# Transformer layer with dense and windowed attention, feed-forward and gated embedding stages

A Trainium2 kernel in raw Bass, and a series of changes to it. Each change is traced through the code, then its result is given.

The kernel runs in five stages over 1536 tokens: normalised input projections into `qkv`, attention, output projection, feed-forward and a gated embedding stage. In the attention stage each pair of heads is cut into 24 items: the Tensor engine forms scores and transposes probabilities, the Scalar engine takes exponentials, the Vector engine takes row maxima and low-order remainders, and Pool computes key remainders and sums of squares. Operands are split into a high and a low float32r part so that several matmuls recover the precision. Every engine runs its own instruction stream, and counted semaphores such as `s_rdy`, `t_rdy`, `t_free`, `o_done` and `o_acc` order the shared buffers and PSUM banks.

## The inputs

The reference program's inputs, by name, type and shape:

~~~text
x_prompt: float32 [1, 512, 1024]
x_sample: float32 [1, 1024, 1024]
p_prompt: float32 [1, 1, 512, 256]
p_sample: float32 [1, 1, 1024, 256]
attn_norm: float32 [1, 1024]
w_in: float32 [1, 1024, 2304]
q_norm_a: float32 [1, 64]
k_norm_a: float32 [1, 64]
rpb_b: float32 [1, 8, 15, 31]
out_norm_a: float32 [1, 512]
out_norm_b: float32 [1, 512]
w_out: float32 [1, 1024, 1024]
ffn_norm: float32 [1, 1024]
w_up: float32 [1, 1024, 5632]
conv_w: float32 [1, 3, 5632]
conv_b: float32 [1, 5632]
w_down: float32 [1, 2816, 1024]
ple_norm: float32 [1, 1024]
w_ple_gate: float32 [1, 1024, 1024]
w_ple: float32 [1, 256, 1024]
final_norm: float32 [1024]
~~~

## The kernel

This version passes the check below. Parts that the changes do not touch are left out, as marked.

~~~python
from contextlib import ExitStack
import numpy as np
import concourse.bass as bass
from concourse import mybir
F32 = mybir.dt.float32
F32R = mybir.dt.float32r
ALU = mybir.AluOpType
ACT = mybir.ActivationFunctionType
AXX = mybir.AxisListType.X
P = 128
D = 1024
KT = D // P
TP, TS = 512, 1024
T = TP + TS
GT = 512
G = T // GT
DH = 64
NPAIR_A, NPAIR_B = 4, 4
NPAIR = NPAIR_A + NPAIR_B
FF = 2816
NJ = FF // P
PLE = 256
EPS = 1e-6
GRID = 64
NA_KH, NA_KW = 8, 16
RPB_R, RPB_C = 2 * NA_KH - 1, 2 * NA_KW - 1
RPB_PAD = GRID - NA_KW
NEG = 1e30
QSCALE = 1.0 / np.sqrt(DH)
N_IN = 18
N_OUT = 8
N_FF = 3 * NJ
N_PLE = 12
# ... lines 34 to 36 left out
NW = PLE0 + N_PLE
NA_TILES = 5
ITEMS = 24
# ... lines 40 to 43 left out
def window(kind, m):
# ... lines 45 to 48 left out
    r = 2 * (t if g == 0 else 4 * (g - 1) + t)
    first = min(max(r - NA_KH // 2, 0), rows - NA_KH)
    base = 0 if g == 0 else TP
    last = min(max(r + 1 - NA_KH // 2, 0), rows - NA_KH)
    if last > first:
        return base + first * GRID, (NA_KH + 1) * GRID, "mid", 0
    return base + first * GRID, NA_KH * GRID, "edge", first - r + NA_KH - 2
def key_blocks(width):
    return [(k, min(P, width - P * k)) for k in range(-(-width // P))]
V1_AT = 6
V0_AT = ITEMS - 1
FILLS = {("V", 0): 0, ("V", 1): V1_AT + 2}
for _m in range(ITEMS):
    FILLS["T", _m] = _m + 1 + (_m > V1_AT)
NFILL = len(FILLS)
def build(nc, a):
    ctx = ExitStack()
    with ctx:
        def sem(name):
            return ctx.enter_context(nc.semaphore(name))
        base = ((nc.sbuf_base + 31) // 32) * 32
        KB = 1024
        class Region:
            def __init__(self, at):
                self.at = at
# ... lines 74 to 85 left out
        tok_r = c("tok_r", [24])
        rsum = c("rsum", [ITEMS])
        nmax = c("nmax", [ITEMS])
        rinv = c("rinv", [2, 4])
        ident = c("ident", [P])
# ... lines 91 to 98 left out
        NH = c("NH", [KT, T], F32R)
        NL = c("NL", [KT, T], F32R)
        WH = c("WH", [2, D], F32R)
        WL = c("WL", [2, D], F32R)
        raw = c("raw", [2, D])
        H0 = c.at
        H = c("H", [KT, T])
        X0 = c.at
        END = nc.sbuf_usable_end
# ... lines 108 to 123 left out
        QS = [c(f"QS{s}", [T], F32R) for s in range(2)]
        KH = [c(f"KH{s}", [T], F32R) for s in range(2)]
        KL = [c(f"KL{s}", [T], F32R) for s in range(2)]
        VT = [c(f"VT{s}", [T // P, P], F32R) for s in range(2)]
        PTH = c("PTH", [2, TS // P, 2 * P], F32R)
        PTL = c("PTL", [2, TS // P, 2 * P], F32R)
        qraw = [c(f"qraw{s}", [T]) for s in range(2)]
        kraw = [c(f"kraw{s}", [T]) for s in range(2)]
        PR = c("PR", [2, TS])
        SC = c("SC", [2, 9 * GRID])
        TR = c("TR", [14, GRID])
# ... lines 135 to 140 left out
        TE = [c(f"TE{s}", [14, GRID]) for s in range(2)]
        TM = [c(f"TM{s}", [9, GRID]) for s in range(2)]
# ... lines 143 to 153 left out
        MH = c("MH", [T], F32R)
        ML = c("ML", [T], F32R)
# ... lines 156 to 158 left out
        PH = c("PH", [2, T], F32R)
        PL = c("PL", [2, T], F32R)
        sqd = nc.alloc_sbuf_tensor_at("sqd", [P, 2, GT], F32, offset=X0 + 12 * KB)
        ps = ctx.enter_context(nc.psum_tensor("ps", [P, 8, GT], F32))
        def flat(t):
            return t.rearrange("p a b -> p (a b)")
        def at_least(eng, s, v):
            if not isinstance(v, int) or v > 0:
                eng.wait_ge(s, v)
        def cols(g, n=GT):
            return slice(g * n, (g + 1) * n)
# ... lines 170 to 194 left out
        def split_hi(act, n, slot, scaled):
            if scaled is None:
                act.wait_ge(w_ld[slot], landed(n, slot))
            else:
# ... lines 199 to 201 left out
        def split_lo(dve, n, slot):
            dve.wait_ge(w_hi, n + 1)
            nc.vector.tensor_tensor(WL[:, slot, :], raw[:, slot, :], WH[:, slot, :].bitcast(F32),
                                    ALU.subtract).then_inc(w_lo, 1)
        def three_pass(out, wh, wl, xh, xl, first, last):
            nc.tensor.matmul(out, wh, xh, start=first, stop=False)
            nc.tensor.matmul(out, wh, xl, start=False, stop=False)
            return nc.tensor.matmul(out, wl, xh, start=False, stop=last)
# ... lines 210 to 214 left out
        st_mm, st_std, st_r, st_bc, st_ok = (sem(f"st_{x}") for x in ("mm", "std", "r", "bc", "ok"))
        def rms_sums(pe, parts, bank):
            j = 0
            for acc, ones, n in parts:
                for i in range(n):
                    mm = nc.tensor.matmul(ps[:, bank, j:j + 1], acc[:, cols(i, P)], ones[:, 0:1], start=True, stop=True)
# ... lines 221 to 228 left out
        def rms_spread(pe, call, b, number, bank, free=None):
            pe.wait_ge(st_r, call)
            if free is not None:
                pe.wait_ge(st_ok, free)
            for j in range(4):
# ... lines 234 to 239 left out
        x_ld = [sem(f"x_ld{k}") for k in range(KT)]
        x_sq, x_acc, x_hi, x_lo = (sem(f"x_{x}") for x in ("sq", "acc", "hi", "lo"))
        p_rdy = sem("p_rdy")
        a_ev, b_ev = sem("a_ev"), sem("b_ev")
        q_sq, q_mean, q_std, q_rec, q_n, q_rot, q_part, q_fin = (
            sem(f"q_{x}") for x in ("sq", "mean", "std", "rec", "n", "rot", "part", "fin"))
        st_a, st_b = sem("st_a"), sem("st_b")
        BODIES = N_IN // 2
# ... lines 248 to 252 left out
        def signal_group(mm, g):
            mm.then_inc(p_rdy if g < 2 else w_done, 1)
        def s1_sync(sp):
# ... lines 256 to 264 left out
            for t, name in consts:
                v = t[:] if len(t.shape) == 2 else flat(t[:])
                nc.sync.dma_start(v, a[name]).then_inc(c_ld, 16)
            load_weight(sp, 1, 1, wait=False)
# ... lines 269 to 271 left out
            def body(i, head):
                load_weight(sp, i * 2 + 2, 0)
                load_weight(sp, i * 2 + 3, 1)
                first = i if head else i * 2
                second = i + NA_TILES if head else i * 2 + 1
                sp.wait_ge(q_fin if head else a_ev, (i + 1) * 3)
                nc.sync.dma_start(a["qkv"][bass.ds(first, 1)].rearrange("a p n -> p (a n)"), oa[:]).then_inc(st_a, 16)
                sp.wait_ge(b_ev, (i + 1) * 3)
                nc.sync.dma_start(a["qkv"][bass.ds(second, 1)].rearrange("a p n -> p (a n)"), ob[:]).then_inc(st_b, 16)
# ... lines 281 to 291 left out
        NCONST = 14
# ... lines 293 to 311 left out
        def s1_tensor(pe):
# ... lines 313 to 328 left out
            def rot(i, g):
                pe.wait_ge(q_n, i * 3 + g + 1)
                at_least(pe, q_part, (i * 3 + g) * 2)
                nc.tensor.matmul(ps[:, 7, :], perm[:], qn[:, g % 2, :], start=True, stop=True).then_inc(q_rot, 1)
            def body(i, first=False):
                for g in range(G):
                    if first:
                        sums(g)
                        pe.wait_ge(x_lo, KT * (g + 1))
                    main(i, g, 0)
                    if first:
                        spread(g)
                    if g == 1:
                        mean(i, 0)
                mean(i, 1)
                rot(i, 0)
                if first:
                    pe.wait_ge(st_ok, G)
                main(i, 0, 1)
                mean(i, 2)
                rot(i, 1)
                main(i, 1, 1)
                rot(i, 2)
                main(i, 2, 1)
# ... lines 353 to 408 left out
        def s1_vector(dve):
# ... lines 410 to 486 left out
            for second in range(2):
                for g in range(G):
                    out_plain(BODIES - 1, g, second)
        q_ld, k_ld, v_ld, t_ld, q_hi, k_hi, q_lo, k_lo, tab = (
            [sem(f"{x}{s}") for s in range(2)] for x in ("q_ld", "k_ld", "v_ld", "t_ld", "q_hi", "k_hi", "q_lo", "k_lo", "tab"))
        zeroed, pe_passed, dve_passed = sem("zeroed"), sem("pe_passed"), sem("dve_passed")
        s_rdy, m_done, e_done = sem("s_rdy"), sem("m_done"), sem("e_done")
        t_rdy, t_hi, t_free = ([sem(f"{x}{b}") for b in range(2)] for x in ("t_rdy", "t_hi", "t_free"))
        ri_ok, r_rdy, pv_done, o_copy, o_sum, o_done, o_sq, o_acc = (
            sem(x) for x in ("ri_ok", "r_rdy", "pv_done", "o_copy", "o_sum", "o_done", "o_sq", "o_acc"))
        O_FREE = T_FREE = ACC_FREE_O = TAB_FREE = 1
        TBANK, PVBANK, RBANK = 4, 6, 7
        QROW = {"A": lambda i: (i, 4, 5), "B": lambda i: (i * 3 + 6, i * 3 + 7, i * 3 + 8)}
        def probs(m, w):
            return PR[:, m % 2, 0:w]
        def score_bank(m, w):
            return flat(ps[:, 2 * (m % 2):2 * (m % 2) + 2, :])[:, 0:w]
        def split_blocks(w):
            b = key_blocks(w)
            h = len(b) // 2
            return [b[:h] + b[2 * h:], b[h:2 * h]]
        def places(w):
            b0, b1 = split_blocks(w)
            return sorted((kb, kn, n) for n, (kb, kn) in enumerate(b0 + b1))
        def fills(p, name):
            return p * NFILL + FILLS[name] + 1
        def turned_dst(t, m, w, b):
            n0 = len(split_blocks(w)[0])
            n = len(split_blocks(w)[b])
            return t[:, (m // 2) % 2, n0 * b:n0 * b + n, cols(m % 2, P)]
        def turned_src(b, n):
            return ps[:, TBANK + b, 0:n * P].rearrange("p (a c) -> p a c", c=P)
        def value_src(b):
            return ps[:, TBANK + b, 0:6 * DH].rearrange("p (a c) -> p a c", c=DH)
        def every_pair(eng, step):
            def steps(kind, p, i, ms, before, after):
                for m in ms:
                    step(kind, p, i, m, before, after)
            steps("A", 0, 0, range(2), None, "A")
            for kind, p0, n, then in (("A", 0, NPAIR_A, "B"), ("B", NPAIR_A, NPAIR_B, None)):
                with eng.Fori(0, n - 1) as i:
                    steps(kind, i + p0, i, range(2, ITEMS), kind, kind)
                    steps(kind, i + (p0 + 1), i + 1, range(2), kind, kind)
                steps(kind, p0 + n - 1, n - 1, range(2, ITEMS), kind, then)
                if then:
                    steps(then, p0 + n, 0, range(2), kind, then)
            step("B", NPAIR, None, 0, "B", None)
            step("B", NPAIR, None, 1, "B", None)
        def s2_sync(sp):
            def load(kind, p, i, s, first=False):
                q, k, v = QROW[kind](i)
                rows = cols(s, DH)
                for row, dst, hi, lo, done in ((q, qraw, q_hi, q_lo, q_ld), (k, kraw, k_hi, k_lo, k_ld)):
                    if not first:
                        sp.wait_ge(lo[s], p)
                    for half in range(2):
                        src = a["qkv"][bass.ds(row, 1), rows, :].rearrange("a p n -> p (a n)")
                        nc.sync.dma_start(dst[s][cols(half, DH), :], src).then_inc(done[s], 16)
                if not first:
                    sp.wait_ge(t_rdy[1], fills(p - 1, ("V", s)))
                src = a["qkv"][bass.ds(v, 1), rows, :].rearrange("a p n -> p (a n)")
                nc.sync.dma_start(vraw[rows, :], src).then_inc(v_ld[s], 16)
                if kind == "B":
                    sp.wait_ge(tab[1 - s], i * 3 + s + TAB_FREE)
                    for half in range(2):
                        src = bass.AP(tensor=a["rpb_tensor"], offset=(i * 2 + s) * (RPB_R * RPB_C) + RPB_C * (1 - half),
                                      ap=[[1, GRID], [RPB_C, 14], [1, GRID]])
                        nc.sync.dma_start(TR[cols(half, GRID), :, :], src).then_inc(t_ld[s], 16)
            for s in range(2):
                load("A", 0, 0, s, first=True)
            with sp.Fori(1, NPAIR_A) as i:
                for s in range(2):
                    load("A", i, i, s)
            with sp.Fori(0, NPAIR_B) as i:
                for s in range(2):
                    load("B", i + NPAIR_A, i, s)
        def s2_pool(pool):
            for s, count in ((o_done, O_FREE), (o_acc, ACC_FREE_O), (t_free[0], T_FREE), (t_free[1], T_FREE),
                             (tab[0], TAB_FREE), (tab[1], TAB_FREE)):
                pool.sem_inc(s, count)
            def keys_low(p, s):
                pool.wait_ge(k_hi[s], p + 1)
                nc.gpsimd.tensor_tensor(KL[s][:], kraw[s][:], KH[s][:].bitcast(F32), ALU.subtract).then_inc(k_lo[s], 1)
                pool.wait_ge(k_lo[s], p + 1)
            keys_low(0, 0)
            for s in range(2):
                for n, (v, value) in enumerate(((TM[s][GRID:P, 0, :], NEG), (TM[s][0:GRID, NA_KH, :], NEG), (acc_o[s][:], 0.0))):
                    at_least(pool, zeroed, 3 * s + n)
                    nc.gpsimd.memset(v, value).then_inc(zeroed, 1)
            pool.wait_ge(zeroed, 6)
            def body(half, p, last=False):
                pool.wait_ge(o_acc, p * 6 + ACC_FREE_O)
                keys_low(p, 1)
                for b in range(6):
                    s, g = divmod(b, 3)
                    if b == 3 and not last:
                        pool.wait_ge(o_acc, p * 6 + b + ACC_FREE_O)
                        keys_low(p + 1, 0)
                    rows = cols(s, DH)
                    pool.wait_ge(o_done, p * 6 + b + 1 + O_FREE)
                    pool.wait_ge(o_acc, p * 6 + b + ACC_FREE_O)
                    src = H[rows, bass.ds(p, 1), cols(g)].rearrange("p a n -> p (a n)")
                    nc.gpsimd.tensor_tensor(sqo[rows, :], src, src, ALU.mult).then_inc(o_sq, 1)
                    pool.wait_ge(o_sq, p * 6 + b + 1)
                    v = acc_o[half][rows, cols(g)]
                    nc.gpsimd.tensor_tensor(v, v, sqo[rows, :], ALU.add).then_inc(o_acc, 1)
            with pool.Fori(0, NPAIR_A) as i:
                body(0, i)
            with pool.Fori(NPAIR_A, NPAIR - 1) as i:
                body(1, i)
            body(1, NPAIR - 1, last=True)
        def s2_tensor(pe):
            def values(p, s):
                pe.wait_ge(v_ld[s], (p + 1) * 16)
                for b in range(2):
                    pe.wait_ge(t_free[b], fills(p, ("V", s)) - 1 + T_FREE)
                    pe.sem_inc(pe_passed, 1)
                    for j in range(6):
                        mm = nc.tensor.transpose(ps[:, TBANK + b, cols(j, DH)], vraw[cols(s, DH), cols(6 * b + j, P)],
                                                 ident[cols(s, DH), cols(s, DH)])
                    mm.then_inc(t_rdy[b], 1)
            def scores(kind, p, m):
                s, g, t, _ = item(m)
                k0, w, _, _ = window(kind, m)
                if m % 12 == 0:
                    pe.wait_ge(q_lo[s], p + 1)
                    pe.wait_ge(k_lo[s], p + 1)
                q = QS[s][:, g * GT + t * P:g * GT + (t + 1) * P]
                for c0 in range(0, w, GT):
# ... lines 616 to 618 left out
                    mm = nc.tensor.matmul(out, q, KL[s][:, k0 + c0:k0 + c0 + n], start=False, stop=True)
                mm.then_inc(s_rdy, 1)
            def turn(kind, p, m):
                _, w, _, _ = window(kind, m)
                pe.wait_ge(e_done, p * ITEMS + m + 1)
                for b, blocks in enumerate(split_blocks(w)):
                    pe.wait_ge(t_free[b], fills(p, ("T", m)) - 1 + T_FREE)
                    for j, (kb, kn) in enumerate(blocks):
                        src = probs(m, w)[:, kb * P:kb * P + kn]
                        mm = nc.tensor.transpose(ps[0:kn, TBANK + b, cols(j, P)], src, ident[:, :])
                    mm.then_inc(t_rdy[b], 1)
            def norm_row(p, b):
                pe.wait_ge(ri_ok, p * 6 + b + 1)
                pe.wait_ge(o_done, p * 6 + b + O_FREE)
                for t in range(4):
                    mm = nc.tensor.transpose(ps[:, RBANK, cols(t, P)], rinv[:, b % 2, t:t + 1].to_broadcast([P, P]),
                                             ident[:, :])
                mm.then_inc(r_rdy, 1)
            def weigh(kind, p, b, m, queries, part=0, parts=1):
                s = b // 3
                k0, w, _, _ = window(kind, m)
                at = (m % 4) * P
                pe.wait_ge(t_free[0], fills(p, ("T", m + queries // P - 1)) + T_FREE)
                pe.wait_ge(t_free[1], fills(p, ("T", m + queries // P - 1)) + T_FREE)
                pe.wait_ge(o_done, p * 6 + b + O_FREE)
                todo = places(w)
                todo = todo[len(todo) * part // parts:len(todo) * (part + 1) // parts]
                c0 = (m % 2) * P
                for kb, kn, n in todo:
                    for x in (PTH, PTL):
                        mm = nc.tensor.matmul(ps[:, PVBANK, at:at + queries], VT[s][0:kn, k0 // P + kb, :],
                                              x[0:kn, (m // 2) % 2, n, c0:c0 + queries],
                                              start=(kb == 0 and x is PTH), stop=(part == parts - 1 and kb == todo[-1][0] and x is PTL))
                return mm
            def weigh_step(kind, p, m):
                if kind == "A":
                    first = 2 * (m // 2 - 1)
                    b = first // 4
                    mm = weigh("A", p, b, first, 2 * P, m % 2, 2)
                    if m % 4 == 1:
                        mm.then_inc(pv_done, 1)
                elif m % 2 == 0:
                    b = (m - 2) // 4
                    weigh("B", p, b, m - 2, P)
                    mm = weigh("B", p, b, m - 1, P)
                    if m % 4 == 0:
                        mm.then_inc(pv_done, 1)
            def step(kind, p, i, m, before, after):
                if i is not None:
                    if m + 2 < ITEMS:
                        pe.wait_ge(e_done if kind == "A" else m_done, p * ITEMS + m + 1)
                        scores(kind, p, m + 2)
                    elif after:
                        pe.wait_ge(e_done if kind == "A" else m_done, p * ITEMS + m + 1)
                        scores(after, p + 1, m + 2 - ITEMS)
                    turn(kind, p, m)
                    if m % 4 == 3:
                        norm_row(p, m // 4)
                if m >= 2:
                    weigh_step(kind, p, m)
                elif before:
                    weigh_step(before, p - 1, m + ITEMS)
                if m == V1_AT:
                    values(p, 1)
                if m == V0_AT and after:
                    values(p + 1, 0)
            values(0, 0)
            scores("A", 0, 0)
            scores("A", 0, 1)
            every_pair(pe, step)
        def s2_scalar(act):
            def queries(p, s):
                act.wait_ge(q_ld[s], (p + 1) * 32)
                at_least(act, s_rdy, p * ITEMS + 1 if s else p * ITEMS - 12)
                nc.scalar.activation(QS[s][:], qraw[s][:], ACT.Copy, scale=-QSCALE).then_inc(q_hi[s], 1)
            def keys(p, s):
                act.wait_ge(k_ld[s], (p + 1) * 32)
                at_least(act, s_rdy, p * ITEMS + 1 if s else p * ITEMS - 12)
                nc.scalar.activation(KH[s][:], kraw[s][:], ACT.Copy).then_inc(k_hi[s], 1)
            def values(p, s):
# ... lines 699 to 701 left out
            def exps(kind, p, m):
                _, w, _, _ = window(kind, m)
                act.wait_ge(m_done, p * ITEMS + m + 1)
                src = score_bank(m, w) if kind == "A" else SC[:, m % 2, 0:w]
                nc.scalar.activation(probs(m, w), src, ACT.Exp, bias=nmax[:, m:m + 1], scale=-1.0,
                                     accum_out=rsum[:, m:m + 1]).then_inc(e_done, 1)
            def turned(kind, p, m, b):
                _, w, _, _ = window(kind, m)
                act.wait_ge(t_rdy[b], fills(p, ("T", m)))
                nc.scalar.activation(turned_dst(PTH, m, w, b), turned_src(b, len(split_blocks(w)[b])),
                                     ACT.Copy).then_inc(t_hi[b], 1)
            def out_copy(p, b):
# ... lines 714 to 716 left out
                nc.scalar.activation(osum[cols(s, DH), :], ps[DH:P, PVBANK, :], ACT.Copy).then_inc(o_copy, 1)
            def step(kind, p, i, m, before, after):
                own = kind if m >= 2 else before
                q, n = (p, m) if m >= 2 else (p - 1, m + ITEMS)
                block_over = own and n % 4 == 1 and n >= 5
                if block_over and own == "B":
                    out_copy(q, (n - 5) // 4)
                if i is None:
                    return
                turned(kind, p, m, 0)
                turned(kind, p, m, 1)
                if m + 2 < ITEMS:
                    exps(kind, p, m + 2)
                elif after:
                    exps(after, p + 1, m + 2 - ITEMS)
                if m == V1_AT:
                    values(p, 1)
                if m == V0_AT and after:
                    values(p + 1, 0)
                if block_over and own == "A":
                    out_copy(q, (n - 5) // 4)
                if m == 2:
                    queries(p, 1)
                if m == 4:
                    keys(p, 1)
                if m == 12 and after:
                    queries(p + 1, 0)
                if m == 14 and after:
                    keys(p + 1, 0)
            queries(0, 0)
# ... lines 747 to 751 left out
        def s2_vector(dve):
            def queries_low(p, s):
                dve.wait_ge(q_hi[s], p + 1)
                v = QS[s][DH:P, :]
                nc.vector.scalar_tensor_tensor(v, qraw[s][DH:P, :], -QSCALE, v.bitcast(F32), ALU.mult,
                                               ALU.subtract).then_inc(q_lo[s], 1)
            def table(i, s):
                dve.wait_ge(t_ld[s], i * 32 + 32)
                mirrored = bass.AP(tensor=TR, offset=GRID - 1, ap=[[14 * GRID, P], [GRID, 14], [-1, GRID]])
                nc.vector.scalar_tensor_tensor(TE[s][:], mirrored, -1.0, colmask[:].unsqueeze(1).to_broadcast([P, 14, GRID]),
                                               ALU.mult, ALU.add).then_inc(tab[s], 1)
                dve.wait_ge(tab[s], i * 3 + 1 + TAB_FREE)
                nc.vector.tensor_copy(TM[s][0:GRID, 0:NA_KH, :], TE[s][0:GRID, 2:2 + NA_KH, :]).then_inc(tab[s], 1)
                nc.vector.tensor_copy(TM[s][GRID:P, 1:NA_KH + 1, :], TE[s][GRID:P, 3:3 + NA_KH, :]).then_inc(tab[s], 1)
                dve.wait_ge(tab[s], i * 3 + 3 + TAB_FREE)
            def values_low(p, s):
                for b in range(2):
                    dve.wait_ge(t_hi[b], fills(p, ("V", s)))
                    nc.vector.tensor_tensor(VT[s][:, 6 * b:6 * b + 6, DH:P], value_src(b),
                                            VT[s][:, 6 * b:6 * b + 6, 0:DH].bitcast(F32), ALU.subtract).then_inc(t_free[b], 1)
            def row_max(kind, p, m):
                s, g, t, _ = item(m)
                _, w, which, r0 = window(kind, m)
                if kind == "A":
                    dve.wait_ge(s_rdy, p * ITEMS + m + 1)
                    nc.vector.tensor_reduce(nmax[:, m:m + 1], score_bank(m, w), AXX, ALU.min).then_inc(m_done, 1)
                else:
                    dve.wait_ge(e_done, p * ITEMS + m - 1)
                    dve.wait_ge(s_rdy, p * ITEMS + m + 1)
                    dve.sem_inc(dve_passed, 1)
                    table_rows = flat((TM if which == "mid" else TE)[s][:, r0:r0 + w // GRID, :])
                    nc.vector.tensor_tensor_reduce(out=SC[:, m % 2, 0:w], in0=score_bank(m, w), in1=table_rows, scale=1.0,
                                                   scalar=3e38, op0=ALU.add, op1=ALU.min,
                                                   accum_out=nmax[:, m:m + 1]).then_inc(m_done, 1)
            def turned_low(kind, p, m, b):
                _, w, _, _ = window(kind, m)
                dve.wait_ge(t_hi[b], fills(p, ("T", m)))
                nc.vector.tensor_tensor(turned_dst(PTL, m, w, b), turned_src(b, len(split_blocks(w)[b])),
                                        turned_dst(PTH, m, w, b).bitcast(F32), ALU.subtract).then_inc(t_free[b], 1)
            def inverse(p, b):
                dve.wait_ge(e_done, p * ITEMS + 4 * b + 4)
                nc.vector.reciprocal(rinv[:, b % 2, :], rsum[:, 4 * b:4 * b + 4]).then_inc(ri_ok, 1)
            def out(p, b):
                s, g = divmod(b, 3)
                rows = cols(s, DH)
                dve.wait_ge(o_copy, p * 6 + b + 1)
                nc.vector.tensor_tensor(osum[rows, :], ps[0:DH, PVBANK, :], osum[rows, :], ALU.add).then_inc(o_sum, 1)
                dve.wait_ge(o_sum, p * 6 + b + 1)
                dve.wait_ge(r_rdy, p * 6 + b + 1)
                dst = H[rows, bass.ds(p, 1), cols(g)].rearrange("p a n -> p (a n)")
                nc.vector.tensor_tensor(dst, osum[rows, :], ps[rows, RBANK, :], ALU.mult).then_inc(o_done, 1)
            def step(kind, p, i, m, before, after):
                own = kind if m >= 2 else before
                q, n = (p, m) if m >= 2 else (p - 1, m + ITEMS)
                block_over = own and n % 4 == 1 and n >= 5
                if block_over and own == "B":
                    out(q, (n - 5) // 4)
                if i is not None:
                    if m + 2 < ITEMS:
                        row_max(kind, p, m + 2)
                    elif after:
                        row_max(after, p + 1, m + 2 - ITEMS)
                    turned_low(kind, p, m, 0)
                    turned_low(kind, p, m, 1)
                    if m % 4 == 2:
                        inverse(p, m // 4)
                    if m == V1_AT:
                        values_low(p, 1)
                    if m == V0_AT and after:
                        values_low(p + 1, 0)
                    if m == 3:
                        queries_low(p, 1)
                    if m == 13 and after:
                        queries_low(p + 1, 0)
                    if m == 7 and kind == "B":
                        table(i, 1)
                    if m == 16 and after == "B":
                        table(0 if kind == "A" else i + 1, 0)
                if block_over and own == "A":
                    out(q, (n - 5) // 4)
            dve.wait_ge(zeroed, 6)
            queries_low(0, 0)
            values_low(0, 0)
            row_max("A", 0, 0)
            row_max("A", 0, 1)
            every_pair(dve, step)
        oh_hi, oh_lo, r_free, r_t, r_s, h_up, h_sq, h_acc, acc_zero = (
            sem(x) for x in ("oh_hi", "oh_lo", "r_free", "r_t", "r_s", "h_up", "h_sq", "h_acc", "acc_zero"))
        o_rdy = sem("o_rdy")
        def s3_sync(sp):
            load_weight(sp, OUT0, 0)
            load_weight(sp, OUT0 + 1, 1)
            for k in range(KT):
                sp.wait_ge(oh_lo, (G - 1) * KT + k + 1)
                nc.sync.dma_start(H[:, k, :], a["xT"][cols(k, P), :]).then_inc(x_ld[k], 16)
            with sp.Fori(0, N_OUT // 2) as i:
                load_weight(sp, i * 2 + (OUT0 + 2), 0)
                load_weight(sp, i * 2 + (OUT0 + 3), 1)
        def s3_pool(pool):
            pool.sem_inc(h_acc, 1)
            nc.gpsimd.memset(rstd_h[:], 0.0).then_inc(acc_zero, 1)
            scale_weight(pool, OUT0, 0, 1, OUT0 + 1)
            scale_weight(pool, OUT0 + 1, 1, 1, OUT0 + 2)
            pool.wait_ge(acc_zero, 1)
            def body(i, last=False):
                for second in range(2):
                    if not last:
                        scale_weight(pool, i * 2 + (OUT0 + 2 + second), second, 1, None)
                    for g in range(G):
                        c = i * 6 + (3 * second + g)
                        pool.wait_ge(h_sq, c + 1)
                        pool.wait_ge(h_acc, c + 1)
                        nc.gpsimd.tensor_tensor(rstd_h[:, cols(g)], rstd_h[:, cols(g)], sqh[:, (3 * second + g) % 2, :],
                                                ALU.add).then_inc(h_acc, 1)
# ... lines 866 to 870 left out
        def s3_tensor(pe):
            rms_sums(pe, [(acc_o[0], ones_half, 12), (acc_o[1], ones_half, 12)], 6)
            for b in range(6):
                rms_spread(pe, G + 1, b, G + b + 1, 7 - b % 2, G + b - 1 if b > 1 else None)
            def body(i, first=False):
                for second in range(2):
                    n = i * 2 + (OUT0 + second)
                    pe.wait_ge(w_lo, n + 1)
                    for g in range(G):
                        c = i * 6 + (3 * second + g)
                        if first and second == 0:
                            pe.wait_ge(oh_lo, KT * (g + 1))
                        at_least(pe, r_free, (c - G) * 2 + 2)
                        project(ps[:, 2 * g, :], second, g, range(KT // 2))
                        mm = project(ps[:, 2 * g + 1, :], second, g, range(KT // 2, KT))
                        mm.then_inc(o_rdy if g < 2 else w_done, 1)
# ... lines 887 to 901 left out
            def body(i):
                for second in range(2):
                    n = i * 2 + (OUT0 + second)
                    split_hi(act, n + 1, 1 - second, n + 2)
                    for g in range(G):
                        c = i * 6 + (3 * second + g)
                        act.wait_ge(h_up, c + 1)
                        at_least(act, h_acc, c)
                        src = H[:, bass.ds(i * 2 + second, 1), cols(g)].rearrange("p a n -> p (a n)")
                        nc.scalar.activation(sqh[:, (3 * second + g) % 2, :], src, ACT.Square).then_inc(h_sq, 1)
# ... lines 912 to 914 left out
        def s3_vector(dve):
# ... lines 916 to 922 left out
            dve.wait_ge(st_ok, G + 6)
            def body(i, first=False):
                for second in range(2):
                    n = i * 2 + (OUT0 + second)
                    split_lo(dve, n + 1, 1 - second)
                    for g in range(G):
                        c = i * 6 + (3 * second + g)
                        if g < 2:
                            dve.wait_ge(o_rdy, i * 4 + (2 * second + g + 1))
                        else:
                            dve.wait_ge(w_done, n + 1)
                        for half in range(2):
                            nc.vector.tensor_tensor(to[:, g % 2, half, :], ps[:, 2 * g + half, :],
                                                    acc_o[half][:, cols(g)], ALU.mult).then_inc(r_free, 1)
                        dve.wait_ge(r_free, c * 2 + 2)
                        nc.vector.tensor_tensor(to[:, g % 2, 0, :], to[:, g % 2, 0, :], to[:, g % 2, 1, :],
                                                ALU.add).then_inc(r_t, 1)
                        if first and g == 0:
                            dve.wait_ge(x_ld[second], 16 * (G + 1))
                        elif g == 0:
                            pass
                        dve.wait_ge(r_t, c + 1)
                        h = H[:, bass.ds(i * 2 + second, 1), cols(g)].rearrange("p a n -> p (a n)")
                        nc.vector.tensor_tensor(h, h, to[:, g % 2, 0, :], ALU.add).then_inc(h_up, 1)
# ... lines 947 to 954 left out
        H_FREE = 2
        CALL4, ROW4 = G + 2, G + 6
        NTILE = KT * G
        def first_tile(j):
            return j * 3 + (FF0 - 1)
# ... lines 960 to 975 left out
            def body(j, odd):
                n = first_tile(j)
                scale_weight(pool, n, odd, 2, None)
                scale_weight(pool, n + 1, 1 - odd, 2, None)
# ... lines 980 to 988 left out
        def s4_tensor(pe):
            rms_sums(pe, [(rstd_h, ones_d, 12)], 6)
            for b in range(G):
                rms_spread(pe, CALL4, b, ROW4 + b + 1, 7 - b % 2, ROW4 + 1 if b == 2 else None)
            def up(n, slot, bank, freed, first=False):
                pe.wait_ge(w_lo, n + 1)
                at_least(pe, u_done, freed)
                for g in range(G):
                    if first:
                        pe.wait_ge(n_lo, KT * (g + 1))
                    mm = project(ps[:, bank + g, :], slot, g)
# ... lines 1000 to 1012 left out
            def body(j, odd):
                n = first_tile(j)
                up(n, odd, 0, j * 2 - 1)
                up(n + 1, 1 - odd, 3, j * 2)
                down(n + 2, odd, j - 1)
            in_pairs(pe, body)
            down(PLE0 - 1, 1, NJ - 1)
        def s4_scalar(act):
# ... lines 1021 to 1036 left out
            def gate_out(j):
# ... lines 1038 to 1040 left out
                act.wait_ge(mul_ok, j + 2)
                if isinstance(j, int) and j == NJ - 1:
                    act.wait_ge(w_done, PLE0 - 1)
                else:
# ... lines 1045 to 1049 left out
            def body(j, odd, last=False):
                n = first_tile(j)
                scaled = FF0 + 1 + j * 2
                split_hi(act, n + 1, 1 - odd, scaled + 1)
                gate_out(j - 1)
                split_hi(act, n + 2, odd, None)
                centre(j, 0)
                split_hi(act, n + 3, 1 - odd, None if last else scaled + 2)
# ... lines 1058 to 1070 left out
        def s4_vector(dve):
# ... lines 1072 to 1098 left out
            def add_down(j, n, extra=False):
                for c in range(NTILE):
# ... lines 1101 to 1106 left out
                    nc.vector.tensor_tensor(h, h, ps[:, 6 + c % 2, :], ALU.add).then_inc(h_add, 1)
                    if extra and c:
                        rest(c - 1)
                if extra:
# ... lines 1111 to 1120 left out
            def body(j, odd):
                n = first_tile(j)
                split_lo(dve, n + 1, 1 - odd)
                if isinstance(j, int) and j == 1:
                    gate_out(0, FF0 + 1)
                else:
                    gate_out(j - 1, n - 2 if not isinstance(j, int) or j > 1 else FF0 + 1)
                split_lo(dve, n + 2, odd)
                taps(j, 0, n)
                split_lo(dve, n + 3, 1 - odd)
                add_down(j - 1, n + 2)
# ... lines 1132 to 1139 left out
        UP_FREE, ACC_FREE = 6, 2
        NQ = KT // 2
# ... lines 1142 to 1163 left out
            def body(q, odd):
                n = q * 3 + PLE0
                scale_weight(pool, n + 1, 1 - odd, 3, None)
                scale_weight(pool, n + 2, odd, 3, None)
# ... lines 1168 to 1174 left out
            def body(q, odd):
                n = q * 3 + PLE0
                pe.wait_ge(w_lo, n + 1)
                for c in range(6):
                    mm_, g = divmod(c, G)
                    pe.wait_ge(g_up, q * 6 + (c + 1))
                    for k in range(2):
                        w = cols(2 * mm_ + k, P)
                        mm = three_pass(ps[:, c, :], WH[:, odd, w], WL[:, odd, w], PH[:, k, cols(g)], PL[:, k, cols(g)],
                                        k == 0, k == 1)
                    mm.then_inc(pl_rdy if c < 5 else w_done, 1)
                for second in range(2):
                    slot = (odd + 1 + second) % 2
                    pe.wait_ge(w_lo, n + 2 + second)
                    for g in range(G):
                        c = 3 * second + g
                        pe.wait_ge(g_acc, q * 6 + (c - 2 + 1 + ACC_FREE))
                        mm = project(ps[:, 6 + c % 2, :], slot, g)
                        mm.then_inc(gt_rdy if g < 2 else w_done, 1)
# ... lines 1194 to 1207 left out
            def body(q, odd):
                n = q * 3 + PLE0
                split_hi(act, n + 1, 1 - odd, q * 2 + (SCALED4 + 1))
                for second in range(2):
                    slot = (odd + second) % 2
                    split_hi(act, n + 2 + second, slot, q * 2 + (SCALED4 + 2) if second == 0 else None)
                    for g in range(G):
                        c = 3 * second + g
                        act.wait_ge(g_t, q * 6 + (c + 1))
                        nc.scalar.activation(gate_t[:], gate_t[:], ACT.Sigmoid).then_inc(g_sig, 1)
                        act.wait_ge(g_up, q * 6 + (c + 1 + UP_FREE))
                        src = H[:, bass.ds(q * 2 + second, 1), cols(g)].rearrange("p a n -> p (a n)")
                        nc.scalar.activation(ps[:, 6 + c % 2, :], src, ACT.Square).then_inc(g_sq, 1)
# ... lines 1221 to 1233 left out
            def body(q, odd):
                n = q * 3 + PLE0
                split_lo(dve, n + 1, 1 - odd)
                for second in range(2):
                    split_lo(dve, n + 2 + second, (odd + second) % 2)
                    for g in range(G):
                        c = 3 * second + g
                        if g < 2:
                            dve.wait_ge(gt_rdy, q * 4 + (2 * second + g + 1))
                        else:
                            dve.wait_ge(w_done, n + 2 + second)
                        bank = ps[:, 6 + c % 2, :]
                        nc.vector.tensor_tensor(gate_t[:], bank, rstd_h[:, cols(g)], ALU.mult).then_inc(g_t, 1)
                        dve.wait_ge(g_sig, q * 6 + (c + 1))
                        if c < 3:
                            dve.wait_ge(w_done, n + 1)
                        nc.vector.tensor_tensor(gate_t[:], gate_t[:], ps[:, c, :], ALU.mult).then_inc(g_mul, 1)
                        dve.wait_ge(g_mul, q * 6 + (c + 1))
                        h = H[:, bass.ds(q * 2 + second, 1), cols(g)].rearrange("p a n -> p (a n)")
                        nc.vector.tensor_tensor(h, h, gate_t[:], ALU.add).then_inc(g_up, 1)
                        dve.wait_ge(g_sq, q * 6 + (c + 1))
                        nc.vector.tensor_tensor(acc_h[:, cols(g)], acc_h[:, cols(g)], bank, ALU.add).then_inc(g_acc, 1)
# ... lines 1256 to 1318 left out
def shape_constants():
# ... lines 1320 to 1324 left out
    perm = np.zeros((P, P), f)
    first = k[k % 32 < 16]
    perm[first + 16, first] = -1.0
    perm[first, first + 16] = 1.0
    out["perm"] = perm
    t = np.arange(TS)
# ... lines 1331 to 1339 left out
def layout(x):
    def cat_t(p, s):
        return np.concatenate([p.reshape(-1, p.shape[-1]), s.reshape(-1, s.shape[-1])], 0).T
    def feature_rows(v):
        return v.reshape(-1, P).T
    def tile(w, columns):
        return w[:, columns].reshape(-1, P, P).transpose(1, 0, 2).reshape(P, -1)
# ... lines 1347 to 1350 left out
    head = [pair[:P], pair[P:2 * P], pair[2 * P:3 * P], pair[3 * P:], 512 + k]
    plain = [640 + k] + [768 + 512 * part + P * i + k for i in range(4) for part in range(3)]
    order = [y for two in zip(head, plain[:NA_TILES]) for y in two] + plain[NA_TILES:]
    rows = np.concatenate([pair, 512 + np.arange(512)])
    tiles = [tile(w_in, q) for q in order]
    tiles += [tile(w_out[rows], P * m + k) for m in range(KT)]
    def up(j, gate):
        return tile(w_up, FF * gate + P * j + k)
# ... lines 1359 to 1377 left out
def program(nc, arrays):
    a = {}
    for name, v in arrays.items():
        h = nc.dram_tensor(f"in_{name}", v.shape, mybir.dt.from_np(v.dtype), kind="ExternalInput")
# ... lines 1382 to 1384 left out
    a["qkv"] = nc.dram_tensor("qkv", (N_IN, P, T), F32, kind="Internal").ap()
    a["yT"] = nc.dram_tensor("out_yT", (D, T), F32, kind="ExternalOutput").ap()
# ... lines 1387 to 1397 left out
~~~

## The check

Each version is built for the chip and then run in the instruction-level simulator with its race detector on. The run must end, and the outputs must be finite and agree with the reference within bounds. A version can fail by a data race (a PSUM bank conflict among them), a semaphore race, a deadlock, NaN or inf, wrong values, a read of memory that it has not written, or a refusal by the build. The simulator fills memory that was never written with NaN and refuses most reads of bytes that still belong to an earlier tile.

## Change 1, to the kernel above

~~~diff
--- before.py
+++ after.py
@@ -567,7 +567,6 @@
             def keys_low(p, s):
                 pool.wait_ge(k_hi[s], p + 1)
                 nc.gpsimd.tensor_tensor(KL[s][:], kraw[s][:], KH[s][:].bitcast(F32), ALU.subtract).then_inc(k_lo[s], 1)
-                pool.wait_ge(k_lo[s], p + 1)
             keys_low(0, 0)
             for s in range(2):
                 for n, (v, value) in enumerate(((TM[s][GRID:P, 0, :], NEG), (TM[s][0:GRID, NA_KH, :], NEG), (acc_o[s][:], 0.0))):
@@ -575,12 +574,10 @@
                     nc.gpsimd.memset(v, value).then_inc(zeroed, 1)
             pool.wait_ge(zeroed, 6)
             def body(half, p, last=False):
-                pool.wait_ge(o_acc, p * 6 + ACC_FREE_O)
                 keys_low(p, 1)
                 for b in range(6):
                     s, g = divmod(b, 3)
                     if b == 3 and not last:
-                        pool.wait_ge(o_acc, p * 6 + b + ACC_FREE_O)
                         keys_low(p + 1, 0)
                     rows = cols(s, DH)
                     pool.wait_ge(o_done, p * 6 + b + 1 + O_FREE)
~~~

The change removes Pool's wait on `k_lo[s]` at the end of `keys_low` and the two `o_acc` waits ahead of the `keys_low` calls in `body`. Two things are to be checked: whether every reader of `KL[s]` and every overwrite of `kraw[s]`, `KH[s]` and `KL[s]` is ordered by a remaining wait, and whether each reuse of `sqo` and `acc_o` still follows the earlier Pool access.

`scores` still waits for `k_lo[s]` at `p + 1`, and `load` waits for `k_lo[s]` at `p` before refilling `kraw[s]`. `keys` needs that load's `k_ld[s]`, and an `s_rdy` count, before raising the `k_hi[s]` that `keys_low` awaits. Across engines, `KL[s]`, `KH[s]` and `kraw[s]` stay ordered.

For `sqo` and `acc_o`, the remaining `pool.wait_ge(o_acc, p * 6 + b + ACC_FREE_O)` counts the initial 1 and all `p * 6 + b` earlier additions, so each reuse follows them.

Pool against itself remains. `keys_low(0, 0)` writes partitions 0 to 127. Next comes the memset of `TM[s][GRID:P, 0, :]`, on 64 to 127; its `at_least` value is 0, which emits no wait. The Trainium skill's "GPSIMD Engine Reference" says consecutive Pool instructions are no barrier between Q7 cores. Each core takes 16 partitions counted from the instruction's start, so 64 to 79 are the subtraction's fifth share but the memset's first. Two unsynchronised cores write them, though in different buffers: a race. The top of `body` repeats this from `p = 1`, behind the addition on 64 to 127, but the memset issues earlier.

Verdict: it fails with a data race.

Result: the version failed with a data race.

~~~text
RaceCondition: Serialization hazard (Pool instruction with Q7 core 4 writing SBUF partitions 64-79 then Pool instruction with Q7 core 0 writing SBUF partitions 64-79): the earlier instruction is Pool instruction #45 and engine Pool is only synchronized with Pool instructions through #44 when the current instruction issues; two Q7 cores both reading, or both writing, the same 16 SBUF partitions at the same time can corrupt data and hang the Pool engine (seen on trn2 hardware). Make the Pool engine wait for the earlier instruction's completion before it issues the current one.
Earlier instruction:
I-652 :  PL TensorTensor wait:S[k_hi0]>=1 out=[dt.float32r@KL0_87_set:[[1536, 128], [1, 1536]]] in=[dt.float32@kraw0_95_set:[[1536, 128], [1, 1536]], dt.float32@KH0_85_set:[[1536, 128], [1, 1536]]] op=AluOpType.subtract  update:S[k_lo0]++1
[cut]
~~~

## Change 2, to the kernel above

~~~diff
--- before.py
+++ after.py
@@ -642,25 +642,21 @@
                 pe.wait_ge(t_free[1], fills(p, ("T", m + queries // P - 1)) + T_FREE)
                 pe.wait_ge(o_done, p * 6 + b + O_FREE)
                 todo = places(w)
-                todo = todo[len(todo) * part // parts:len(todo) * (part + 1) // parts]
                 c0 = (m % 2) * P
                 for kb, kn, n in todo:
                     for x in (PTH, PTL):
                         mm = nc.tensor.matmul(ps[:, PVBANK, at:at + queries], VT[s][0:kn, k0 // P + kb, :],
                                               x[0:kn, (m // 2) % 2, n, c0:c0 + queries],
-                                              start=(kb == 0 and x is PTH), stop=(part == parts - 1 and kb == todo[-1][0] and x is PTL))
+                                              start=(kb == 0 and x is PTH), stop=(kb == todo[-1][0] and x is PTL))
                 return mm
             def weigh_step(kind, p, m):
-                if kind == "A":
-                    first = 2 * (m // 2 - 1)
-                    b = first // 4
-                    mm = weigh("A", p, b, first, 2 * P, m % 2, 2)
+                if kind == "A" and m % 2 == 1:
+                    mm = weigh(kind, p, (m - 3) // 4, m - 3, 2 * P)
                     if m % 4 == 1:
                         mm.then_inc(pv_done, 1)
-                elif m % 2 == 0:
-                    b = (m - 2) // 4
-                    weigh("B", p, b, m - 2, P)
-                    mm = weigh("B", p, b, m - 1, P)
+                if kind == "B" and m % 2 == 0:
+                    weigh(kind, p, (m - 2) // 4, m - 2, P)
+                    mm = weigh(kind, p, (m - 2) // 4, m - 1, P)
                     if m % 4 == 0:
                         mm.then_inc(pv_done, 1)
             def step(kind, p, i, m, before, after):
~~~

The change makes kind "A" issue all of a tile pair's matmuls in one `weigh` call at odd `m`, instead of half at each of two steps. Two things are to be checked: whether the `PTH` and `PTL` slots read at the odd step still hold that pair's blocks, and whether the `start` and `stop` flags and `pv_done` still cover each complete sum in `PVBANK`.

At odd `m` the call starts at item `m - 3`, so `m` = 3, 5, ..., 25 covers items 0, 2, ..., 22 with their successors. Its slot is `((m - 3) // 2) % 2`; step `m` turns into the other slot, and this one is next written by `turned` at step `m + 1`. That write waits for `t_rdy[b]` from `turn` at `m + 1`, issued after the weighing. The Trainium skill's "TensorE: Matmul & The Clock Gate" has matmuls complete in program order, so the reads are over; `turned_low` follows through `t_hi[b]`. The `t_free` waits name item `m - 2`, so both items' blocks are written first.

`places(w)` is sorted, so a call sets `start` once, at `kb == 0` with `PTH`, and `stop` once, at the last block with `PTL`. A pair fills 256 columns of `PVBANK`. The second pair's `start` clears bits, not data, and the first sum is already complete. `pv_done` rises at `m` = 5, 9, ..., 25, on the last matmul of blocks 0 to 5, and the `o_done` wait still precedes each block's writes.

Verdict: it passes the check.

Result: the version passed the check.

## Change 3, to the kernel above

~~~diff
--- before.py
+++ after.py
@@ -580,7 +580,6 @@
                 for b in range(6):
                     s, g = divmod(b, 3)
                     if b == 3 and not last:
-                        pool.wait_ge(o_acc, p * 6 + b + ACC_FREE_O)
                         keys_low(p + 1, 0)
                     rows = cols(s, DH)
                     pool.wait_ge(o_done, p * 6 + b + 1 + O_FREE)
~~~

The change removes the Pool wait on `o_acc` that stood before `keys_low(p + 1, 0)` at `b == 3`. Two things are to be checked: whether `k_hi[0]` alone orders the new write of `KL[0]` after the last matmul in `scores` that reads the old one, and whether the `o_acc` wait later in the same iteration still orders `sqo` and `acc_o`.

`keys_low(p + 1, 0)` waits for `k_hi[0]` at `p + 2`, raised by `keys(p + 1, 0)` on the Scalar engine. That call first waits for `s_rdy` at `(p + 1) * 24 - 12`, which is `p * 24 + 12`. `weigh` takes `s = b // 3` with four items per block, so head 0 owns items 0 to 11, and each item raises `s_rdy` on its last matmul, a reader of `KL`. All twelve have read the old `KL[0]` before the new write.

At `b == 3` the later wait asks `o_acc` for `p * 6 + 4`: the initial 1, six per earlier pair and the additions of `b` = 0, 1, 2. `sqo` and `acc_o` are therefore settled before reuse.

The subtraction may now overlap the addition of `b = 2`. That addition covers partitions 0 to 63 and the subtraction 0 to 127, both from 0, so each Q7 core keeps its own 16 partitions in its own order, on different buffers. The `k_lo[s]` wait ending `keys_low` still precedes the write of `sqo` from partition 64.

Verdict: it passes the check.

Result: the version passed the check.
